# A change to a kernel

A Trainium2 kernel in raw Bass. Each change is traced through the code before it is run; then its result is given, and at the end why.

## The inputs

From the reference program:

~~~python
D_MODEL = 1024
BATCH = 1
SEQ = 512
DEPTH = 2
CHUNK = 64
N_META = 16
N_A_LAYERS = DEPTH // 2
N_B_LAYERS = DEPTH - N_A_LAYERS
CONV_W = 3
HEAD_DIM = 64
N_HEADS = D_MODEL // (2 * HEAD_DIM)
ROT_DIM = HEAD_DIM // 4
ROPE_THETA = 500000.0
Q_BLOCK = 128
N_GROUPS = 4
EXPERTS_PER_GROUP = 8
N_EXPERTS = N_GROUPS * EXPERTS_PER_GROUP
TOP_K = 2
D_EXPERT = 512
ROW_BLOCK = 128
EPS = 1e-6
kernel_name = "yoco_shortconv_diffattn_hiermoe"
_drawn_inputs = setup_inputs
def setup_inputs(seed: int = 0) -> dict:
    key = jax.random.key(seed)
    ks = jax.random.split(key, 24)
    d, f, e = D_MODEL, D_EXPERT, N_EXPERTS
    nrm = lambda k, shp, s: jax.random.normal(k, shp, jnp.float32) * s
    gain = lambda k, shp: 1.0 + 0.02 * jax.random.normal(k, shp, jnp.float32)
    return {
        "x": jax.random.normal(ks[0], (BATCH, SEQ, d), jnp.float32),
        "meta_tokens": nrm(ks[1], (N_META, d), 1.0),
        "a_norm": gain(ks[2], (N_A_LAYERS, d)),
        "a_w_in": nrm(ks[3], (N_A_LAYERS, d, 3 * d), d ** -0.5),
        "a_conv": nrm(ks[4], (N_A_LAYERS, CONV_W, d), CONV_W ** -0.5),
        "a_w_out": nrm(ks[5], (N_A_LAYERS, d, d), d ** -0.5),
        "kv_norm": gain(ks[6], (d,)),
        "w_kv": nrm(ks[7], (d, 2 * d), d ** -0.5),
        "b_norm": gain(ks[8], (N_B_LAYERS, d)),
        "b_w_q": nrm(ks[9], (N_B_LAYERS, d, d), d ** -0.5),
        "b_lambda": nrm(ks[10], (N_B_LAYERS, 4, HEAD_DIM), 0.1),
        "b_subln": gain(ks[11], (N_B_LAYERS, 2 * HEAD_DIM)),
        "b_w_out": nrm(ks[12], (N_B_LAYERS, d, d), d ** -0.5),
        "ffn_norm": gain(ks[13], (DEPTH, d)),
        "r_group": nrm(ks[14], (DEPTH, d, N_GROUPS), d ** -0.5),
        "r_group_b": nrm(ks[15], (DEPTH, N_GROUPS), 0.01),
        "r_expert": nrm(ks[16], (DEPTH, d, e), d ** -0.5),
        "r_expert_b": nrm(ks[17], (DEPTH, e), 0.01),
        "e_gate": nrm(ks[18], (DEPTH, e, d, f), d ** -0.5),
        "e_up": nrm(ks[19], (DEPTH, e, d, f), d ** -0.5),
        "e_down": nrm(ks[20], (DEPTH, e, f, d), f ** -0.5),
        "final_norm": gain(ks[21], (d,)),
    }
def setup_inputs(seed=0):
    import zlib
    import numpy as np
    out = dict(_drawn_inputs(seed))
    spreads = {}
    factors = {'b_norm': 3.684,
     'b_subln': 4.117,
     'r_group_b': 8.0,
     'r_expert_b': 3.019,
     'final_norm': 2.749}
    for name, (base, spread) in spreads.items():
        noise = np.random.default_rng([zlib.crc32(name.encode()), seed]).standard_normal(out[name].shape)
        drawn = base * np.exp(spread * noise) if base else spread * noise
        out[name] = __import__('jax').numpy.asarray(drawn.astype(out[name].dtype))
    for name, factor in factors.items():
        out[name] = (out[name] * factor).astype(out[name].dtype)
    return out
~~~

## The kernel

This version passes the check below. Parts that the changes do not touch are left out, as marked.

~~~python
import math
from contextlib import ExitStack
import concourse.bass as bass
from concourse import mybir
F32 = mybir.dt.float32
F32R = mybir.dt.float32r
U32 = mybir.dt.uint32
I32 = mybir.dt.int32
ALU = mybir.AluOpType
ACT = mybir.ActivationFunctionType
AX = mybir.AxisListType.X
P = 128
D = 1024
KC = D // P
SEQ, META = 512, 16
NX = SEQ // P
LEN = SEQ + META
HALF = LEN // 2
W = 512
FE = 512
FC = FE // P
G, EPG = 4, 8
E = G * EPG
HD, NH = 64, 8
ROT = HD // 4
EPS = 1e-6
LAM_INIT = 0.8 - 0.6 * math.exp(-0.3)
C = 64
NBLK = -(-LEN // C)
SPREAD = 1024
EMPTY = 4 * SPREAD
DH = D // 2
MAXMORE = 16
MORE_STEPS = 2 * MAXMORE + 4
RING = 6
# ... lines 36 to 42 stand in the diff
U_MOE = (U_MOE0, U_MOE1)
ORDER = ("gate", "up", "down")
assert all((U_MOE[l] + 3 * u) % RING < RING - 1 for l in range(2) for u in range(2))
QUARTERS = 4
S_IN, S_AOUT = 0, 3 * KC
S_KVQ = S_AOUT + 2 * QUARTERS
S_BOUT = S_KVQ + 6 * QUARTERS
T_OUT, T_KVQ, T_BOUT = NX + 1, 2 * (NX + 1), 3 * (NX + 1)
PAIRS = E // 2
CONST = {}
_at = 0
for _name, _n in (("ident", P), ("upper", P), ("ones", P), ("iota", E), ("iota100", EPG),
                  ("more", (NBLK - 1) * E), ("cos", 5 * ROT), ("sin", 5 * ROT), ("row", 10), ("slot", C), ("half", 1), ("head", 1), ("eps", 1), ("minus_half", NH)):
    CONST[_name] = (_at, _n)
    _at += _n
NCONST = _at
def rows(t):
    return P if t < NX else META
def cols(t):
    return (META + t * P, META + (t + 1) * P) if t < NX else (0, META)
class Tally:
    def __init__(self, eng, sem):
        self.eng, self.sem, self.n = eng, sem, 0
    def order(self, ins):
        ins.then_inc(self.sem, 1)
        self.n += 1
        self.eng.wait_ge(self.sem, self.n)
def build(nc, x, meta_tokens, a_norm, a_w_in, a_conv, a_w_out, kv_norm, w_kv, b_norm, b_w_q, b_lambda, b_subln,
          b_w_out, ffn_norm, r_group, r_group_b, r_expert, r_expert_b, e_gate, e_up, e_down, final_norm, table, out):
    with ExitStack() as ctx:
        def sb(name, shape, dt=F32):
            return ctx.enter_context(nc.sbuf_tensor(name, shape, dt))
        def sem(name):
            return ctx.enter_context(nc.semaphore(name))
        hn_dram = [nc.dram_tensor(f"hn_rows{l}", [(LEN, SEQ)[l], D], F32).ap() for l in range(2)]
        y_dram = [nc.dram_tensor(f"expert_rows{l}", [2 * SPREAD, D], F32).ap() for l in range(2)]
        hn_halves = [a.rearrange("r (a n) -> (r a) n", a=2) for a in hn_dram]
        y_halves = [a.rearrange("r (a n) -> (r a) n", a=2) for a in y_dram]
        with ExitStack() as names:
            parts = [names.enter_context(nc.sbuf_tensor(f"parts{i}", [P, n], F32R))
                     for i, n in enumerate([UNIT] * RING + [KC * LEN, KC * LEN, (NX + 1) * D, KC * LEN])]
        ring_parts, (act17_parts, front_parts, middle_parts, third_parts) = parts[:RING], parts[RING:]
        ring = sb("ring", [P, RING, UNIT])
        act17 = sb("act17", [P, KC * LEN])
        arena = sb("arena", [P, 2 * KC * LEN + (NX + 1) * D])
        h = sb("h", [P, NX + 1, D])
        nat = sb("nat", [P, 2, D])
# ... lines 90 to 100 left out
        gate = sb("gate", [P, 2, NX + 1])
# ... lines 102 to 105 left out
        counted = sb("counted", [1, E])
        n_more = sb("n_more", [1, 2])
        n_more_i = sb("n_more_i", [1, 1], I32)
        more_i = sb("more_i", [1, 2, MAXMORE], I32)
        small = sb("small", [P, 64])
        rope = sb("rope", [P, 16 * ROT])
        actT = act17[:, :].rearrange("p (k n) -> p k n", k=KC)
        y_out = act17[:, 0:2 * DH].rearrange("p (b n) -> p b n", b=2)
        xT = act17[:, 1024:2048].rearrange("p (b n) -> p b n", b=2)
        hT = act17[:, 2048:2560].rearrange("p (b n) -> p b n", b=2)
        silu = act17[:, 2560:3072].rearrange("p (b n) -> p b n", b=2)
        hidden = act17[:, 3072:3584].rearrange("p (b n) -> p b n", b=2)
        logit = act17[:, 0:180].rearrange("p (t n) -> p t n", t=NX + 1)
        chosen = act17[:, 192:512].rearrange("p (c n) -> p c n", n=E)
        work = act17[:, 512:832].rearrange("p (c n) -> p c n", n=E)
        member = act17[:, 832:1024].rearrange("p (c n) -> p c n", n=E)
        at_slot = act17[:, 2048:2048 + 10 * C].rearrange("p (c n) -> p c n", n=C)
        before = act17[:, 1024:1216].rearrange("p (c n) -> p c n", n=E)
        tab = act17[:, 1216:1216 + 3 * E].rearrange("p (c n) -> p c n", c=3)
        leg = act17[:, 1600:1640].rearrange("p (t n) -> p t n", n=EPG)
        hot = act17[:, 1640:1720].rearrange("p (k t n) -> p k t n", k=2, n=EPG)
        cand = act17[:, 1720:1760].rearrange("p (t n) -> p t n", n=EPG)
        rv = act17[:, 1760:1860].rearrange("p (c t) -> p c t", t=NX + 1)
        scan = act17[0:1, 0:(NBLK - 1) * E]
        spread = act17[0:1, 3072:3072 + (NBLK - 1) * E]
        kT = arena[:, 0:KC * LEN].rearrange("p (k n) -> p k n", k=KC)
# ... lines 132 to 137 stand in the diff
        dst_more = tail[:, 256:256 + (NBLK - 1) * E].bitcast(U32)
        row_of = tail[:, 512:832].rearrange("p (c n) -> p c n", n=E)
        rank_of = tail[:, 832:842]
        rank_b = tail[:, 842:852]
        tab_more = act17[:, 0:3 * 256].rearrange("p (c n) -> p c n", c=3)
        stage = knat[:, :, :].rearrange("p b n -> p (b n)")
        stage_r = stage[:, 0:2 * KC * (G + E)].rearrange("p (l n) -> p l n", l=2)
        stage_lam = stage[:, 576:832]
        stage_conv = stage[0:3 * KC, 832:960]
        va = KC * LEN
        c_gate = arena[:, va:va + 2 * LEN].rearrange("p (b n) -> p b n", b=2)
        cu = arena[:, va + 2 * LEN:va + 3 * LEN + 2]
        z = arena[:, va + 3 * LEN + 2:va + 4 * LEN + 2]
        chunks = lambda ap: ap.rearrange("p (k n) -> p k n", k=KC)
        act17_low = chunks(act17_parts[:, :])
        front_high = chunks(front_parts[:, :])
        third_part = chunks(third_parts[:, :])
        w_high = middle_parts[:, 4 * LEN + 2:4 * LEN + 2 + 2 * UNIT // 4].rearrange("p (b k n) -> p b k n", b=2, k=KC)
        qT = chunks(ring[:, U_QT % RING, :])
        prob = third[:, 0:6 * LEN].rearrange("p (b c n) -> p b c n", b=3, c=2)
        probT = (h[:, NX, 4 * P:8 * P], third[:, 6 * LEN:6 * LEN + 4 * P])
        metaT = third[:, 6 * LEN + 4 * P:6 * LEN + 6 * P].rearrange("p (b n) -> p b n", b=2)
        q_pad = h[:, NX, 0:4 * P].rearrange("p (b c n) -> p b c n", b=2, c=2)
        final_gain = knat[:, :, :].rearrange("p b n -> p (b n)")
        square = final_gain
        def y_in(t, k):
            if t == NX and k == 1:
                return square[0:META, :]
            return arena[0:rows(t), (2 * t + k) * D:(2 * t + k + 1) * D]
        def cst(name, r=P):
            a, n = CONST[name]
            return const[0:r, a:a + n]
        ident = cst("ident")
        ps = ctx.enter_context(nc.psum_tensor("ps", [P, 8, W], F32))
        flat = ps[:, :, :].rearrange("p b n -> p (b n)")
        x_landed = [sem(f"x_landed{t}") for t in range(NX + 1)]
        const_landed = sem("const_landed")
# ... lines 175 to 180 stand in the diff
        w_high_ready, w_low_ready = sem("w_high_ready"), sem("w_low_ready")
        act_high_ready, act_low_ready = sem("act_high_ready"), sem("act_low_ready")
        lam_ready, lam_exp = sem("lam_ready"), sem("lam_exp")
        squared = sem("squared")
        scaled = sem("scaled")
        rstd_ready = sem("rstd_ready")
        turned = [sem(f"turned{n}") for n in range(4)]
        turned_out = [sem(f"turned_out{n}") for n in range(4)]
        in_done, c_copied, u_taken, b_taken = sem("in_done"), sem("c_copied"), sem("u_taken"), sem("b_taken")
        out_done = sem("out_done")
        mixed = sem("mixed")
        logits_done = sem("logits_done")
        hn_stored = [[sem(f"hn_stored{l}{b}") for b in range(2)] for l in range(2)]
        shifted, exped = sem("shifted"), sem("exped")
        members, ranked = sem("members"), sem("ranked")
        placed, more_known = sem("placed"), sem("more_known")
        hidden_ready, hidden_turned = sem("hidden_ready"), sem("hidden_turned")
        tabled, rows_ready = sem("tabled"), sem("rows_ready")
        gathered = [[sem(f"gathered{l}{b}") for b in range(2)] for l in range(2)]
        scattered = [[sem(f"scattered{l}{b}") for b in range(2)] for l in range(2)]
        index_set = [sem(f"index_set{l}") for l in range(2)]
        x_turned, xT_ready = sem("x_turned"), sem("xT_ready")
        silu_ready, hT_ready = sem("silu_ready"), sem("hT_ready")
        y_ready = sem("y_ready")
        more_steps = [sem(f"more_steps{l}") for l in range(2)]
        more_index = [sem(f"more_index{l}") for l in range(2)]
        more_gathered, more_w_landed = [sem(f"more_gathered{l}") for l in range(2)], [sem(f"more_w_landed{l}") for l in range(2)]
        more_turned, more_xT = [sem(f"more_turned{l}") for l in range(2)], [sem(f"more_xT{l}") for l in range(2)]
        more_up, more_silu = [sem(f"more_up{l}") for l in range(2)], [sem(f"more_silu{l}") for l in range(2)]
# ... lines 210 to 212 left out
        more_hT, more_down = [sem(f"more_hT{l}") for l in range(2)], [sem(f"more_down{l}") for l in range(2)]
# ... lines 214 to 220 left out
        a_ready, a_turned, aT_copied, av_done = sem("a_ready"), sem("a_turned"), sem("aT_copied"), sem("av_done")
# ... lines 222 to 235 left out
        SPLITS = {i: n + 1 for n, i in enumerate(SPLIT_ORDER)}
# ... lines 237 to 241 left out
        ROT_JOBS = [p for p, j in enumerate(JOBS) if j[0] != "v"]
        STEPS = [(i, hh) for i in range(NX) for hh in range(NH)]
        def keys(i):
            return META + P * (i + 1)
        def score_view(n):
            i = STEPS[n][0]
            if i < NX - 1:
                return ps[:, 2 * (n % 2):2 * (n % 2) + 2, 0:keys(i)]
            return flat[:, 0:4 * W].rearrange("p (c n) -> p c n", c=2)[:, :, 0:keys(i)]
        MADE = {m + 1 for m in range(U_AOUT, U_MOE0, 2)} | {m + 1 for m in range(U_KVQ, U_QT, 2)} | {m + 1 for m in range(U_BOUT, U_MOE1, 2)} | {U_QT}
        def landing(n):
            return 16 * sum(m not in MADE for m in range(n % RING, n + 1, RING))
        def landed(eng, n):
            eng.wait_ge(ring_landed[n % RING], landing(n))
        def weight_piece(i):
            if i < S_AOUT:
                j, s = divmod(i, 3)
                n = U_IN + 3 * (j // 4) + s
                at = lambda ap: chunks(ap)[:, :, (j % 4) * P:(j % 4 + 1) * P]
                return at(ring[:, n % RING, :]), at(ring_parts[n % RING][:, :]), w_high[:, i % 2], n, None
            base, first = (U_AOUT, S_AOUT) if i < S_KVQ else (U_KVQ, S_KVQ) if i < S_BOUT else (U_BOUT, S_BOUT)
            f, q = divmod(i - first, QUARTERS)
            n = base + 2 * f
            a, b = q * UNIT // QUARTERS, (q + 1) * UNIT // QUARTERS
            return ring[:, n % RING, a:b], ring_parts[n % RING][:, a:b], ring_parts[(n + 1) % RING][:, a:b], n, n + 1
        def act_tile(i):
            group, t = divmod(i, NX + 1)
            a, b = cols(t)
            if group == 3:
                a, b = t * P, (t + 1) * P
            src = (actT, actT2, flat[:, 0:KC * P].rearrange("p (k n) -> p k n", k=KC), actT)[group]
            src = src[:, :, 0:rows(t)] if group == 2 else src[:, :, a:b]
            high = (front_high, front_high, third_part, front_high)[group][:, :, a:b]
# ... lines 275 to 282 stand in the diff
            eng.wait_ge(more_known, layer + 1)
            return eng.value_load(n_more_i[0:1, 0:1], min_val=0, max_val=MAXMORE)
        @block.sync
        def _(sp):
            free_at = {}
            def unit(n, src, **k):
                if n >= RING:
                    sp.wait_ge(unit_used, free_at[n % RING])
                free_at[n % RING] = n + 1
                sp.dma_start(ring[:, n % RING, :].rearrange("p (k n) -> p k n", **k), src).then_inc(ring_landed[n % RING], 16)
            def split_unit(n, src):
                unit(n, src, k=KC)
                free_at[(n + 1) % RING] = n + 2
            sp.dma_start(h[:, 0, :], x[0, 0:P, :]).then_inc(x_landed[0], 16)
            sp.dma_start(const[:, :], table).then_inc(const_landed, 16)
            sp.dma_start(gain[:, 0, :], a_norm[0].rearrange("(p k) -> p k", k=KC)).then_inc(const_landed, 16)
            for t in range(1, NX):
                sp.dma_start(h[:, t, :], x[0, t * P:(t + 1) * P, :]).then_inc(x_landed[t], 16)
            sp.dma_start(h[0:META, NX, :], meta_tokens).then_inc(x_landed[NX], 16)
            w_in = a_w_in[0].rearrange("(p k) n -> p k n", k=KC)
            for f in range(2):
                for s, part in enumerate((1, 2, 0)):
                    unit(U_IN + 3 * f + s, w_in[:, :, part * D + f * W:part * D + (f + 1) * W], k=KC)
            w_o = a_w_out[0].rearrange("(k p) n -> p k n", p=P)
            for f in range(2):
                split_unit(U_AOUT + 2 * f, w_o[:, :, f * W:(f + 1) * W])
            def expert_load(layer, part, ex, dst, landing):
                w = {"gate": e_gate, "up": e_up, "down": e_down}[part][layer, ex].rearrange("o a b -> (o a) b")
                if part == "down":
                    sp.dma_start(dst.rearrange("p (k n) -> p k n", k=FC), w.rearrange("(f p) n -> p f n", p=P)).then_inc(landing, 16)
                else:
                    sp.dma_start(dst.rearrange("p (a m) -> p a m", a=2),
# ... lines 315 to 333 stand in the diff
                    with sp.Fori(0, more) as b:
                        ex = sp.value_load(more_i[0:1, 1, bass.ds(b, 1)], min_val=0, max_val=E - 1)
                        sp.wait_ge(more_down[layer], b + 1)
                        for j, part in enumerate(ORDER):
                            expert_load(layer, part, bass.ds(ex, 1), more_w[:, j, :], more_w_landed[layer])
                sp.nop()
            experts(0)
            wkv = w_kv.rearrange("(p k) n -> p k n", k=KC)
            for f in range(4):
                if f == 1:
                    for t in range(NX + 1):
                        sp.wait_ge(y_landed[0][t], 32)
                split_unit(U_KVQ + 2 * f, wkv[:, :, f * W:(f + 1) * W])
            wq = b_w_q[0].rearrange("(p k) n -> p k n", k=KC)
            for f in range(2):
                split_unit(U_KVQ + 8 + 2 * f, wq[:, :, f * W:(f + 1) * W])
            free_at[U_QT % RING] = U_QT + 1
            wo = b_w_out[0].rearrange("(k p) n -> p k n", p=P)
            for f in range(2):
                split_unit(U_BOUT + 2 * f, wo[:, :, f * W:(f + 1) * W])
            experts(1)
            sp.wait_ge(o_ready, NX)
            sp.dma_start(final_gain, final_norm.partition_broadcast(P)).then_inc(final_landed, 16)
            for t in range(NX):
                sp.wait_ge(final_ready, t + 1)
                sp.dma_start(out[0, t * P:(t + 1) * P, :], nat[:, t % 2, :]).then_inc(stored[t % 2], 16)
            for b in range(2):
                sp.wait_ge(stored[b], 16 * NX // 2)
        @block.gpsimd
        def _(pool):
            def alone():
                pool.sem_inc(passed, 1)
            pool.wait_ge(param_landed, 16 * N_PARAM)
            for l in range(2):
# ... lines 368 to 374 left out
            def moe(layer):
# ... lines 376 to 382 left out
                def gather(b, column, n):
                    nc.gpsimd.tensor_copy(src_now[:, b:b + 1], src_row[:, bass.ds(column, 1)]).then_inc(index_set[layer], 1)
                    pool.wait_ge(index_set[layer], n + 1)
                    alone()
                    pool.indirect_dma_start(nat[:, b, 0:DH], None, hn_halves[layer], bass.IndirectOffsetOnAxis(src_now[:, b:b + 1], 0),
                                            bounds_check=2 * (LEN, SEQ)[layer] - 1, oob_is_err=False).then_inc(gathered[layer][b], 16)
                def pair(q, first, last):
                    for u in range(2):
                        n = q * 4 + 2 + 2 * u if not last else q * 4 + 2 + u
                        pool.wait_ge(y_ready, E * layer + q * 2 + u + 1)
                        if not first:
                            pool.wait_ge(scattered[layer][u], q * 16)
                        nc.gpsimd.tensor_copy(dst_now[:, u:u + 1], dst_row[:, bass.ds(q * 2 + u, 1)]).then_inc(index_set[layer], 1)
                        pool.wait_ge(index_set[layer], n + 1)
                        alone()
                        pool.indirect_dma_start(y_halves[layer], bass.IndirectOffsetOnAxis(dst_now[:, u:u + 1], 0), y_out[:, u, :], None,
                                                bounds_check=4 * SPREAD - 1, oob_is_err=False).then_inc(scattered[layer][u], 16)
                        if not last:
                            pool.wait_ge(x_turned, E * layer + q * 2 + u + 1)
                            gather(u, q * 2 + u + 2, n + 1)
                gather(0, 0, 0)
                gather(1, 1, 1)
                pair(0, True, False)
                with pool.Fori(1, PAIRS - 1) as q:
                    pair(q, False, False)
                pair(PAIRS - 1, False, True)
                for b in range(2):
                    pool.wait_ge(scattered[layer][b], 16 * PAIRS)
                more = load_more(pool, layer)
                with pool.If(more > 0):
                    pool.wait_ge(more_steps[layer], MORE_STEPS)
                    pool.wait_ge(more_rows[layer], 2)
                    with pool.Fori(0, more) as b:
                        column = pool.value_load(more_i[0:1, 0, bass.ds(b, 1)], min_val=0, max_val=(NBLK - 1) * E - 1)
                        nc.gpsimd.tensor_copy(src_now[:, 0:1], src_more[:, bass.ds(column, 1)]).then_inc(more_index[layer], 1)
                        nc.gpsimd.tensor_copy(dst_now[:, 0:1], dst_more[:, bass.ds(column, 1)]).then_inc(more_index[layer], 1)
                        pool.wait_ge(more_index[layer], b * 2 + 2)
                        alone()
                        pool.indirect_dma_start(nat[:, 0, 0:DH], None, hn_halves[layer], bass.IndirectOffsetOnAxis(src_now[:, 0:1], 0),
                                                bounds_check=2 * (LEN, SEQ)[layer] - 1, oob_is_err=False).then_inc(more_gathered[layer], 16)
                        pool.wait_ge(more_y[layer], b + 1)
                        alone()
                        pool.indirect_dma_start(y_halves[layer], bass.IndirectOffsetOnAxis(dst_now[:, 0:1], 0), y_out[:, 0, :], None,
# ... lines 426 to 440 left out
            for n, (i, hh) in enumerate(STEPS):
# ... lines 442 to 449 left out
            pool.wait_ge(q_padded, 2 * len(STEPS))
# ... lines 451 to 453 left out
        def _(act):
            step = Tally(act, act_step)
            for i, g in enumerate((ffn_norm[0], kv_norm, ffn_norm[1], b_norm[0])):
# ... lines 457 to 469 left out
            def root_mean_square(phase, t):
                r = rows(t)
                step.order(nc.scalar.activation(nat[0:r, t % 2, :], h[0:r, t, :], ACT.Square, scale=1.0 / math.sqrt(D),
# ... lines 473 to 483 left out
            def weight_high(i):
                src, _, high, n, n_high = weight_piece(i)
                landed(act, n)
                if n_high is None:
                    if i >= 2:
                        act.wait_ge(in_done, i - 1)
                elif n_high >= RING:
                    act.wait_ge(unit_used, n_high - RING + 1)
                if S_KVQ <= i < S_BOUT:
                    f, q = divmod(i - S_KVQ, QUARTERS)
                    for k in range(2):
                        part = src[:, k * W:(k + 1) * W]
                        nc.scalar.activation(part, part, ACT.Copy, scale=gain[:, 2 if f < 4 else 4, 2 * q + k:2 * q + k + 1]).then_inc(act_step, 1)
# ... lines 497 to 499 left out
            def act_high(i):
# ... lines 501 to 503 left out
                elif group == 1:
                    act.wait_ge(b_taken, KC)
# ... lines 506 to 518 left out
            weight_high(0)
            weight_high(1)
            for j in range(KC):
                weight_high(3 * j + 2)
                act.wait_ge(in_done, 3 * j + 1)
                if j >= 2:
                    act.wait_ge(u_taken, j - 1)
                g = 2 * ((3 * j) % 4)
                nc.scalar.copy(c_gate[:, j % 2, :].rearrange("p (a n) -> p a n", a=2), ps[:, g:g + 2, 0:HALF]).then_inc(c_copied, 1)
                for i in (3 * j + 3, 3 * j + 4):
                    if i < S_AOUT:
                        weight_high(i)
                for q in A_OUT_AT.get(j, ()):
                    weight_high(S_AOUT + q)
            act_high(T_OUT)
            for q in range(QUARTERS):
                weight_high(S_AOUT + QUARTERS + q)
            def moe(layer):
                for t in range(tiles_of(layer)):
                    if t + 1 < tiles_of(layer):
                        act_high((T_OUT, T_BOUT)[layer] + t + 1)
                    act.wait_ge(mixed, (NX + 1) * layer + t + 1)
                    norm_tile(1 + 2 * layer, t)
                for k in range(2):
                    act.wait_ge(shifted, 2 * layer + k + 1)
                    e_view = (cand[:, 0:tiles_of(layer), 0:G], rv[:, 3, 0:tiles_of(layer)])[k]
# ... lines 545 to 556 stand in the diff
                pair(0, True)
                with act.Fori(1, PAIRS) as q:
                    pair(q, False)
                more = load_more(act, layer)
                with act.If(more > 0):
                    act.wait_ge(scattered[layer][0], 16 * PAIRS)
                    with act.Fori(0, more) as b:
                        act.wait_ge(more_up[layer], b + 1)
                        nc.scalar.activation(silu[:, 0, :], ps[:, 2, 0:FE // 2], ACT.Silu).then_inc(more_silu[layer], 1)
                        act.wait_ge(more_h_turned[layer], b + 1)
                        nc.scalar.copy(hT[:, 0, :], ps[:, 4, 0:FE // 2]).then_inc(more_hT[layer], 1)
                        act.wait_ge(more_down[layer], b + 2)
                        nc.scalar.copy(y_out[:, 0, :], ps[:, 6, :]).then_inc(more_y[layer], 1)
                act.nop()
            moe(0)
            for q in range(QUARTERS):
                weight_high(S_KVQ + q)
            for t in range(NX + 1):
                act.wait_ge(combined[0], t + 1)
                norm_tile(2, t)
                act_high(T_KVQ + t)
                if t == 0:
                    act.wait_ge(lam_ready, 1)
                    nc.scalar.activation(lam[:, 2:4], lam[:, 0:2], ACT.Exp).then_inc(lam_exp, 1)
            for p, (kind, f, t) in enumerate(JOBS):
                r = rows(t)
# ... lines 583 to 587 left out
                else:
                    n = ROT_JOBS.index(p)
# ... lines 590 to 595 left out
            def copy_aT(n):
                i = STEPS[n][0]
                act.wait_ge(a_turned, n + 1)
                if n >= 2:
                    act.wait_ge(av_done, n - 1)
# ... lines 601 to 604 left out
            def copy_o(i):
                act.wait_ge(av_done, NH * (i + 1))
# ... lines 607 to 615 left out
            for n, (i, hh) in enumerate(STEPS):
# ... lines 617 to 629 left out
            for n in range(len(STEPS) - 2, len(STEPS)):
                copy_aT(n)
            copy_o(NX - 1)
            act.wait_ge(scores_done, 2 * len(STEPS))
# ... lines 634 to 641 left out
        def _(pe):
            mm = nc.tensor.matmul
            def turn(phase, t):
# ... lines 645 to 651 left out
                for k in range(KC):
                    last = nc.tensor.transpose(flat[:, k * P:k * P + r], nat[0:r, t % 2, k:D:KC], ident[0:r, 0:r])
# ... lines 654 to 661 left out
            for j in range(KC):
                for s in range(3):
# ... lines 664 to 666 left out
                    if g >= 4:
                        jj, ss = divmod(g - 4, 3)
                        pe.wait_ge((c_copied, u_taken, b_taken)[ss], jj + 1)
                    b = 2 * (g % 4)
                    _, low, high, _, _ = weight_piece(g)
                    for k in range(KC):
                        for i, (w, acts) in enumerate(((high, front_high), (high, act17_low), (low, front_high))):
# ... lines 674 to 677 left out
                    if j % 4 == 3:
                        pe.wait_ge(in_done, g + 1)
                        pe.sem_inc(unit_used, 1)
            def product(bank, high, low, n, first_piece):
                w_low, w_high = (chunks(ring_parts[m % RING][:, :]) for m in (n, n + 1))
                for k in range(KC):
                    if first_piece is not None and k % 2 == 0:
                        pe.wait_ge(w_low_ready, SPLITS[first_piece + k // 2])
                    for i, (x, w) in enumerate(((high, w_high), (high, w_low), (low, w_high))):
# ... lines 687 to 707 left out
            def gate_up(b, pair_w):
                for k in range(KC):
                    a, c = divmod(k, KC // 2)
                    x = xT[:, b, (2 * c + a) * C:(2 * c + a + 1) * C]
                    for f in range(2):
                        w = pair_w[:, :, k * FE + f * FE // 2:k * FE + (f + 1) * FE // 2]
                        last = mm(ps[f * C:(f + 1) * C, 2 + b, :].rearrange("p (g n) -> p g n", g=2), x, w, start=(k == 0), stop=(k == KC - 1))
                return last
# ... lines 716 to 725 left out
            def down(b, w):
                for f in range(FC):
                    a, c = divmod(f, 2)
                    for o in range(2):
                        last = mm(ps[o * C:(o + 1) * C, 6 + b, :], hT[:, b, (2 * c + a) * C:(2 * c + a + 1) * C],
                                  w[:, f * D + o * DH:f * D + (o + 1) * DH], start=(f == 0), stop=(f == FC - 1))
                return last
# ... lines 733 to 736 left out
                                  start=(n == 0), stop=(n == 2 * nt - 1))
                return last
            def moe(layer):
                nt = tiles_of(layer)
                ph = 1 + 2 * layer
                for t in range(nt):
                    out_proj(layer, t)
                    if t == nt - 1:
                        pe.wait_ge(out_done, (NX + 1) * layer + nt)
                        pe.sem_inc(unit_used, 4)
                    if t == 0:
                        pe.wait_ge(params_ready, 4)
                    if t >= 1:
                        turn(ph, t - 1)
                    if t >= 2:
                        logits(layer, t - 2)
                turn(ph, nt - 1)
                logits(layer, nt - 2)
                logits(layer, nt - 1)
                pe.wait_ge(members, layer + 1)
                span = (nt + 1) * E
                mm(ps[:, 3, 0:span], cst("upper"), member[:, 0:nt + 1, :].rearrange("p t e -> p (t e)"), start=True, stop=False)
                mm(ps[:, 3, 0:span], cst("ones"), before[:, 0:nt + 1, :].rearrange("p t e -> p (t e)"), start=False, stop=True
                   ).then_inc(ranked, 1)
                pe.wait_ge(placed, layer + 1)
# ... lines 762 to 782 stand in the diff
                with pe.Fori(1, PAIRS - 1) as q:
                    pair(q, False, False)
                pair(PAIRS - 1, False, True)
                more = load_more(pe, layer)
                with pe.If(more > 0):
                    pe.wait_ge(y_ready, E * layer + E)
                    pe.sem_inc(more_down[layer], 1)
                    for b in range(1, NBLK):
                        pe.wait_ge(more_hot[layer], b)
                        table_rows((b - 1) * E, nt).then_inc(more_tabled[layer], 1)
                    with pe.Fori(0, more) as b:
                        pe.wait_ge(more_gathered[layer], b * 16 + 16)
                        turn_block(0).then_inc(more_turned[layer], 1)
                        pe.wait_ge(more_xT[layer], b + 1)
                        pe.wait_ge(more_w_landed[layer], b * 48 + 48)
                        gate_up(0, more_w[:, 0:2, :]).then_inc(more_up[layer], 1)
                        pe.wait_ge(more_hidden[layer], b + 1)
                        turn_hidden(0).then_inc(more_h_turned[layer], 1)
                        pe.wait_ge(more_hT[layer], b + 1)
                        down(0, more_w[:, 2, :]).then_inc(more_down[layer], 1)
                pe.nop()
            moe(0)
            def project(p):
                kind, f, t = JOBS[p]
                r = rows(t)
                u = p // 5 if kind != "q" else 4 + f
                if p >= 4:
                    pe.wait_ge(proj_copied, p - 3)
                if p <= NX:
                    pe.wait_ge(act_low_ready, T_KVQ + t + 1)
                _, high, low = act_tile(T_KVQ + t)
                last = product(ps[0:r, 4 + p % 4, :], high, low, U_KVQ + 2 * u, S_KVQ + u * QUARTERS if t == 0 else None)
                last.then_inc(proj_done, 1)
                if t == (NX - 1 if kind == "q" else NX):
                    pe.wait_ge(proj_done, p + 1)
                    pe.sem_inc(unit_used, 2)
            def turn_rot(n):
                _, f, t = JOBS[ROT_JOBS[n]]
                r = rows(t)
                pe.wait_ge(roped, n + 1)
                if n >= 2:
                    pe.wait_ge(rot_copied, n - 1)
                for c in range(4):
                    last = nc.tensor.transpose(ps[:, 2 + n % 2, c * P:c * P + r], knat[0:r, n % 2, c * P:(c + 1) * P], ident[0:r, 0:r])
                last.then_inc(rot_turned, 1)
            turn(2, 0)
            turn(2, 1)
            nrot = 0
# ... lines 831 to 840 left out
            def scores(n):
                i, hh = STEPS[n]
# ... lines 843 to 854 left out
            def turn_a(n):
                i = STEPS[n][0]
# ... lines 857 to 862 left out
            def weigh(n):
                i, hh = STEPS[n]
# ... lines 865 to 871 left out
                last.then_inc(av_done, 1)
# ... lines 873 to 879 left out
            last_n = len(STEPS) - 1
            for n in range(len(STEPS) + 3):
                if n <= last_n:
                    scores(n)
                if n == last_n:
                    pe.sem_inc(unit_used, 1)
# ... lines 886 to 898 left out
        def _(dve):
# ... lines 900 to 938 left out
            for j in range(KC):
# ... lines 940 to 948 left out
                order(v.tensor_scalar(z, cu[:, 0:LEN], conv[:, j:j + 1], None, ALU.mult))
                for k in (1, 2):
                    order(v.scalar_tensor_tensor(z, cu[:, k:k + LEN], conv[:, k * KC + j:k * KC + j + 1], z, ALU.mult, ALU.add))
# ... lines 952 to 957 left out
                v.tensor_tensor(halves(actT2[:, j, :]), halves(z), ps[:, b:b + 2, 0:HALF], ALU.mult).then_inc(b_taken, 1)
                dve.wait_ge(b_taken, j + 1)
# ... lines 960 to 962 left out
            def first_max(vals, n, width, top, index, onehot):
# ... lines 964 to 968 left out
                order(v.tensor_reduce(index, tmp, AX, ALU.min))
                order(v.tensor_tensor(onehot, iota, bcast(index, width, 2), ALU.is_equal))
            def moe(layer):
# ... lines 972 to 998 left out
                ex = cand[:, 0:nt, 0:G]
                v.tensor_tensor(ex, L[:, :, 0:G], bcast(gtop, G, 2), ALU.subtract).then_inc(shifted, 1)
# ... lines 1001 to 1011 left out
                for k, ik in enumerate((i0, i1)):
# ... lines 1013 to 1042 left out
                order(v.tensor_reduce(psum_g, ex, AX, ALU.add))
# ... lines 1044 to 1048 left out
                order(v.tensor_tensor(gate[:, 0, 0:nt], pg, den, ALU.mult))
                order(v.tensor_tensor(gate[:, 1, 0:nt], gate[:, 0, 0:nt], e1, ALU.mult))
# ... lines 1051 to 1065 left out
                def pair(q, last):
                    for u in range(2):
                        dve.wait_ge(silu_ready, E * layer + q * 2 + u + 1)
                        v.tensor_tensor(hidden[:, u, :], silu[:, u, :], ps[:, 2 + u, FE // 2:], ALU.mult).then_inc(hidden_ready, 1)
                        if not (last and u == 1):
                            dve.wait_ge(x_turned, E * layer + q * 2 + u + 2)
                            take_x(1 - u).then_inc(xT_ready, 1)
                dve.wait_ge(x_turned, E * layer + 1)
                take_x(0).then_inc(xT_ready, 1)
                with dve.Fori(0, PAIRS - 1) as q:
                    pair(q, False)
                pair(PAIRS - 1, True)
                dve.wait_ge(more_known, layer + 1)
                more = load_more(dve, layer)
                with dve.If(more > 0):
                    dve.wait_ge(scattered[layer][0], 16 * PAIRS)
                    dve.wait_ge(scattered[layer][1], 16 * PAIRS)
# ... lines 1083 to 1107 left out
                    with dve.Fori(0, more) as b:
# ... lines 1109 to 1113 left out
            def combine(layer, t):
                r = rows(t)
                dve.wait_ge(y_landed[layer][t], 32)
                order(v.scalar_tensor_tensor(h[0:r, t, :], y_in(t, 0), gate[0:r, 0, t:t + 1], h[0:r, t, :], ALU.mult, ALU.add))
                v.scalar_tensor_tensor(h[0:r, t, :], y_in(t, 1), gate[0:r, 1, t:t + 1], h[0:r, t, :], ALU.mult, ALU.add
# ... lines 1119 to 1150 left out
            for p in range(len(JOBS)):
                if p in ROT_JOBS:
                    n = ROT_JOBS.index(p)
# ... lines 1154 to 1162 left out
            def maxima(n):
                i = STEPS[n][0]
# ... lines 1165 to 1173 left out
            def difference(n):
                k = keys(STEPS[n][0])
# ... lines 1176 to 1196 left out
            for n in range(len(STEPS)):
# ... lines 1198 to 1208 left out
            difference(len(STEPS) - 1)
# ... lines 1210 to 1252 left out
def kernel(**inputs):
# ... lines 1254 to 1265 left out
    args.append(nc.dram_tensor("out", (1, SEQ, D), F32, kind="ExternalOutput").ap())
# ... lines 1267 to 1269 left out
~~~

## The check

Each version is built for the chip and then run in the instruction-level simulator with its race detector on. The run must end, and the outputs must be finite and agree with the reference within bounds. A version can fail by a data race, a semaphore race, a deadlock, NaN or inf, wrong values, a read of memory that it has not written, or a refusal by the build. The simulator fills memory that was never written with NaN and refuses most reads of bytes that still belong to an earlier tile. The race detector takes semaphore waits and drains, with what follows from them, as order. Queue order serves between TensorE's matmuls and transposes, except in the row-tile case below; on another engine it does not order a compute instruction's write after an earlier compute instruction's read, whatever the distance. It also counts as data races, when nothing orders them, two engines on one PSUM bank and 32-partition quadrant, reads included; two matmuls from different row tiles of one tiling mode into one bank and quadrant; and two Pool instructions in which different Q7 cores both read or both write the same 16 partitions, the cores being counted from each operand's start partition. A wait on an engine's compute instruction covers its earlier compute instructions. Most reads of SBUF or PSUM bytes last written under another tensor's name are refused, padding included.

## Change 1, to the kernel above

~~~diff
--- before.py
+++ after.py
@@ -36,7 +36,7 @@
 UNIT = KC * W
 U_IN, U_AOUT = 0, 6
 U_MOE0 = U_AOUT + 4
-U_KVQ = U_MOE0 + 3 * E
+U_KVQ = U_MOE0 + 3 * (E - 1)
 U_QT = U_KVQ + 12
 U_BOUT = U_QT + 1
 U_MOE1 = U_BOUT + 4
@@ -132,6 +132,8 @@
         V = arena[:, KC * LEN:KC * LEN + 5 * D].rearrange("p (t n) -> p t n", n=D)
         third = arena[:, KC * LEN + 5 * D:]
         actT2 = third.rearrange("p (k n) -> p k n", k=KC)
+        lead_w = arena[:, 0:2 * KC * LEN].rearrange("p (u n) -> p u n", u=2)[:, :, 0:UNIT]
+        lead_down = arena[:, KC * LEN + 5 * D:KC * LEN + 5 * D + UNIT]
         more_w = arena[:, 0:3 * UNIT].rearrange("p (u n) -> p u n", u=3)
         tail = arena[:, 3 * UNIT:]
         src_more = tail[:, 0:(NBLK - 1) * E].bitcast(U32)
@@ -175,6 +177,7 @@
         param_landed = sem("param_landed")
         ring_landed = [sem(f"ring_landed{s}") for s in range(RING)]
         unit_used = sem("unit_used")
+        lead_landed, lead_down_landed, lead_used = sem("lead_landed"), sem("lead_down_landed"), sem("lead_used")
         passed = sem("passed")
         dve_step, act_step = sem("dve_step"), sem("act_step")
         params_ready, conv_turned, conv_ready = sem("params_ready"), sem("conv_turned"), sem("conv_ready")
@@ -275,8 +278,8 @@
             low = (act17_low, third_part, act17_low, act17_low)[group][:, :, a:b]
             return src, high, low
         def expert_unit(layer, q, u, part):
-            n = U_MOE[layer] + 3 * u + ORDER.index(part)
-            return n % RING, landing(n) + 16 * q
+            n = U_MOE[layer] + 3 * (1 - u) + ORDER.index(part)
+            return n % RING, landing(n) + 16 * q - (0 if u else 16)
         def bcast(ap, n, at):
             return ap.unsqueeze(at).to_broadcast([*ap.shape[:at], n, *ap.shape[at:]])
         def load_more(eng, layer):
@@ -315,19 +318,35 @@
                                  w.rearrange("(a p c) n -> p a (c n)", a=2, c=KC // 2)).then_inc(landing, 16)
             def experts(layer):
                 done = {"gate": 2, "up": 2, "down": 3}
-                def pair(q, first):
+                def load(e, part, wait):
+                    q, u = e
+                    n = U_MOE[layer] + 3 * u + ORDER.index(part)
+                    sp.wait_ge(unit_used, free_at[n % RING] if wait is None else wait)
+                    expert_load(layer, part, bass.ds(q * 2 + 1 + u, 1), ring[:, n % RING, :], ring_landed[n % RING])
+                    free_at[n % RING] = U_MOE[layer] + 3 * (E - 2 - u) + done[part]
+                def pair(q):
                     for u in range(2):
-                        for j, part in enumerate(ORDER):
-                            n = U_MOE[layer] + 3 * u + j
-                            if first:
-                                sp.wait_ge(unit_used, free_at[n % RING])
-                            else:
-                                sp.wait_ge(unit_used, q * 6 + (U_MOE[layer] - 6 + 3 * u + done[part]))
-                            expert_load(layer, part, bass.ds(q * 2 + u, 1), ring[:, n % RING, :], ring_landed[n % RING])
-                            free_at[n % RING] = U_MOE[layer] + 3 * (E - 2 + u) + done[part]
-                pair(0, True)
-                with sp.Fori(1, PAIRS) as q:
-                    pair(q, False)
+                        for part in ORDER:
+                            load((q, u), part, q * 6 + (U_MOE[layer] - 6 + 3 * u + done[part]))
+                load((0, 0), "gate", None)
+                load((0, 0), "up", None)
+                if layer == 0:
+                    sp.wait_ge(b_taken, KC)
+                else:
+                    sp.wait_ge(av_done, len(STEPS))
+                    expert_load(layer, "down", bass.ds(0, 1), lead_down, lead_down_landed)
+                expert_load(layer, "up", bass.ds(0, 1), lead_w[:, 1, :], lead_landed)
+                sp.wait_ge(unit_used, U_MOE[layer])
+                expert_load(layer, "gate", bass.ds(0, 1), lead_w[:, 0, :], lead_landed)
+                if layer == 0:
+                    expert_load(layer, "down", bass.ds(0, 1), lead_down, lead_down_landed)
+                load((0, 0), "down", None)
+                for part in ORDER:
+                    load((0, 1), part, None)
+                with sp.Fori(1, PAIRS - 1) as q:
+                    pair(q)
+                for part in ORDER:
+                    load((PAIRS - 1, 0), part, (PAIRS - 1) * 6 + U_MOE[layer] - 6 + done[part])
                 more = load_more(sp, layer)
                 with sp.If(more > 0):
                     sp.wait_ge(more_steps[layer], MORE_STEPS)
@@ -545,12 +564,18 @@
                     nc.scalar.activation(e_view, e_view, ACT.Exp).then_inc(exped, 1)
                 def pair(q, first):
                     for u in range(2):
-                        base = U_MOE[layer] + 3 * u
-                        act.wait_ge(unit_used, q * 6 + base + 2)
+                        base, lead = U_MOE[layer] + 3 * (u - 1), first and u == 0
+                        if lead:
+                            act.wait_ge(lead_used, 2 * layer + 1)
+                        else:
+                            act.wait_ge(unit_used, q * 6 + base + 2)
                         nc.scalar.activation(silu[:, u, :], ps[:, 2 + u, 0:FE // 2], ACT.Silu).then_inc(silu_ready, 1)
                         act.wait_ge(hidden_turned, E * layer + q * 2 + u + 1)
                         nc.scalar.copy(hT[:, u, :], ps[:, 4 + u, 0:FE // 2]).then_inc(hT_ready, 1)
-                        act.wait_ge(unit_used, q * 6 + base + 3)
+                        if lead:
+                            act.wait_ge(lead_used, 2 * layer + 2)
+                        else:
+                            act.wait_ge(unit_used, q * 6 + base + 3)
                         if not first:
                             act.wait_ge(scattered[layer][u], q * 16)
                         nc.scalar.copy(y_out[:, u, :], ps[:, 6 + u, :]).then_inc(y_ready, 1)
@@ -762,21 +787,33 @@
                 table_rows(0, nt).then_inc(tabled, 1)
                 def pair(q, first, last_pair):
                     for u in range(2):
-                        (gs, gv), (us, uv), (ds, dv) = (expert_unit(layer, q, u, part) for part in ("gate", "up", "down"))
-                        pe.wait_ge(ring_landed[gs], gv)
-                        pe.wait_ge(ring_landed[us], uv)
-                        pe.wait_ge(xT_ready, E * layer + q * 2 + u + 1)
-                        gate_up(u, ring[:, gs:us + 1, :]).then_inc(unit_used, 2)
+                        lead = first and u == 0
+                        (gs, gv), (us, uv), (ds, dv) = (expert_unit(layer, q, u, part) for part in ORDER)
+                        if lead:
+                            pe.wait_ge(lead_landed, 32 * (layer + 1))
+                            pe.wait_ge(xT_ready, E * layer + 1)
+                            gate_up(0, lead_w).then_inc(lead_used, 1)
+                        else:
+                            pe.wait_ge(ring_landed[gs], gv)
+                            pe.wait_ge(ring_landed[us], uv)
+                            pe.wait_ge(xT_ready, E * layer + q * 2 + u + 1)
+                            gate_up(u, ring[:, gs:us + 1, :]).then_inc(unit_used, 2)
                         if not (last_pair and u == 1):
                             pe.wait_ge(gathered[layer][1 - u], q * 16 + 16 * (1 + u))
                             turn_block(1 - u).then_inc(x_turned, 1)
                         pe.wait_ge(hidden_ready, E * layer + q * 2 + u + 1)
                         turn_hidden(u).then_inc(hidden_turned, 1)
-                        pe.wait_ge(ring_landed[ds], dv)
+                        if lead:
+                            pe.wait_ge(lead_down_landed, 16 * (layer + 1))
+                        else:
+                            pe.wait_ge(ring_landed[ds], dv)
                         if not first:
                             pe.wait_ge(y_ready, E * layer + q * 2 + u - 1)
                         pe.wait_ge(hT_ready, E * layer + q * 2 + u + 1)
-                        down(u, ring[:, ds, :]).then_inc(unit_used, 1)
+                        if lead:
+                            down(0, lead_down).then_inc(lead_used, 1)
+                        else:
+                            down(u, ring[:, ds, :]).then_inc(unit_used, 1)
                 pe.wait_ge(gathered[layer][0], 16)
                 turn_block(0).then_inc(x_turned, 1)
                 pair(0, True, False)
~~~

### Trace

1. The diff, hunk by hunk.
   - U_KVQ: 106 becomes 10+93=103, so U_QT=115, U_BOUT=116, U_MOE1=120.
   - Views: `lead_w` is arena columns 0:4096 and 4224:8320. `lead_down` is arena 9344:13440.
   - Three semaphores are added: `lead_landed`, `lead_down_landed`, `lead_used`.
   - `expert_unit`: ring unit index is shifted by one expert.
   - SP `experts`: expert 0 goes to the arena, experts 1..31 to the ring.
   - Act `pair`: thresholds are shifted, and the lead expert uses `lead_used`.
   - PE `pair`: the lead expert reads the lead buffers.

2. Constants. The assert asks (U_MOE+3u)%6<5. 10 and 13 give 4 and 1; 120 and 123 give 0 and 3. It holds, and each gate/up pair is adjacent in the ring. Made units are 7, 9, 104..114 even, 115, 117 and 119; `landing` leaves them out symbolically. `unit_used` runs 6 after the input product, 10 after out_proj, 10+93=103 after the experts, 115 after KVQ, 116 after QT and 120 after BOUT, which equals U_MOE1.

3. SP ring loads. Ring index r=2q+u holds expert r+1. The first trips are r=0 and r=1, the loop q=1..14 gives r=2..29, and the tail gives r=30, expert 31: 31 loads. For q=1, u=0, gate, layer 0 the wait is 6+(10-6+0+2)=12, the count after r=0's gate_up. For q=14, u=1, down it is 84+4+3+3=94; r=27 ends at 10+81+3=94. The final gate waits 90+4+2=96, and r=28 gives 10+84+2=96. `free_at` for u=0 ends at 10+90+done (r=30), and for u=1 at 10+87+done (r=29). These are consistent.

4. PE and Act thresholds. Expert 1 (q=0,u=1) takes n=10 and landing(10). Expert 2 (q=1,u=0) takes n=13 and landing(13)+16-16, its first landing. Expert 30 (q=15,u=0) is r=29, and landing(13)+224 is the 15th load of that slot. Act for q=0,u=1 waits 12, and for q=1,u=0 it waits 6+7+2=15=10+3+2. The lead waits are 1 and 2 in layer 0 and 3 and 4 in layer 1, matching two PE increments per layer. `lead_landed` reaches 32 then 64 only when both DMAs are complete, as the Trainium skill's DMA page requires by waiting for the full count.

5. Does SP block anything that PE needs? In layer 0 it waits `b_taken` 8 after the A_OUT units have been issued, then `unit_used` 10, which out_proj supplies. In layer 1 slot 1 waits for 116, given at the last scores step; `av_done` then follows without further SP work, and 120 comes from the output projection, whose weights are already issued. KVQ unit 103 uses slot 1 and waits 10+87+2=99, reachable. No cycle appears.

6. Lead up region, 4224:8320. In layer 0 it covers `c_gate` 4224:5280, `cu` 5280:5810, `z` 5810:6338 and `w_high` 6338:8386. `b_taken` 8 follows DVE's last use of z, and the last DVE product reads the last input-product banks, so PE has finished the w_high reads. In layer 1 it is V, and `av_done` 32 follows the last weigh. This closes.

7. Lead gate region, 0:4096. It is front_high, read by PE in out_proj. SP waits `unit_used` >= U_MOE, which PE raises after `out_done` nt. This closes in both layers. The moving operand `pair_w[:, :, k * FE + ...]` has step 4224 in its second dimension, within one partition row, and is legal.

8. Lead down region, 9344:13440. Its first users in layer 0 are actT2 and third_part, whose readers finish before `unit_used` 10. In layer 1 they are third_part again, then prob, `probT[1]` and metaT; weigh is last, under `av_done`. The earlier tenants are ordered.

9. Are there tenants during routing? `tail = arena[:, 3 * UNIT:]` starts at 12288. `src_more` is 12288:12544, `dst_more` 12544:12800, `row_of = tail[:, 512:832]` is 12800:13120, `rank_of` is 13120:13130 and `rank_b` 13130:13140. All lie inside 9344:13440. The overlap is 1152 columns, of which the last 300 are unused by the named views.

10. When are they live? `table_rows` is called for block 0 before the pairs (`table_rows(0, nt).then_inc(tabled, 1)`) and again in the more branch (`table_rows((b - 1) * E, nt)`). Its matmuls run n=0..2*nt-1, ten values in layer 0, matching the 10 columns of at_slot and of `row_of`. The body that names its operands and the DVE lines writing `row_of` and `rank_of` are left out. The printed layout still constrains them. The act17 sources (chosen 192:512, work 512:832, member 832:1024, before 1024:1216) are overwritten during the experts by y_out 0:1024 and xT 1024:2048, while the more branch still needs ranks and rows. `tail` sits beyond `more_w`, where such values survive. So `row_of` and `rank_of` are naturally produced in routing, before `placed`, and kept.

11. Does anything order them against the lead_down DMA? In layer 0 the DMA is issued after `unit_used` 10, when routing still lies ahead, and it transfers 2 MiB. `lead_down_landed` is waited on only by PE, inside the first pair, after `table_rows(0, nt)` has been issued. The printed DVE part is untouched and has no wait on that semaphore. DVE's write of `row_of` and the DMA's write of columns 12800:13120 therefore have no order between them, nor does PE's block-0 read of `row_of`.

12. Layer 1 repeats this: the DMA is issued after `av_done` and DVE's routing writes follow with no landing wait. Even if the DMA had landed earlier, routing would overwrite part of the down weights that `down(0, lead_down)` reads: within w columns 3456:3786 of 4096, chunk f=3. Values would be wrong too, but the unordered pair comes first.

13. Could the tail be touched only in the more branch? There DVE waits `scattered[layer][0]` at 256, long after PE used lead_down, so that reading would be safe. It would need the ranks held in some unseen buffer. The names and the block-0 call of the shared routine make this less likely.

14. Forecast. Ring counts, thresholds and the front and middle lead regions close. The third region overlaps `row_of` and `rank_of`, with nothing printed ordering DMA against DVE and PE. A data race in layer 0 is expected first; wrong expert-0 values would be the later consequence. The remaining doubt is in the omitted routing lines.

Verdict before the run: it fails with a data race (chance of passing: 17 in 100).

### Result

The version failed with a data race.

~~~text
RaceCondition: Single-core race (core 0)
WRITE(arena) without proper synchronization with prior op WRITE(arena) that updates lead_down_landed to 16, but this WRITE only waited on lead_down_landed >= 0. The prior op is SDMA packets on HWDGE queue of SP (qSPDynamicHW) engines 0,1,2,3,4,5,6,7,8,9,10,11,12,13,14,15 (#19 on engine 0).
Prior Instruction I-77 :  SP DMACopy out=[dt.float32@arena_set+9344:[[13568, 128], [1024, 4], [1, 1024]]] in=[dt.float32@in_e_down_set:[[1024, 128], [131072, 4], [1, 1024]]] queue=qSPDynamicHW mode=Copy oob_is_err=True cce_op=AluOpType.bypass single_packet=False ant_dge_precooked=True  update:S[lead_down_landed]+=16
Current Instruction I-6610 : DVE TensorTensor out=[dt.float32@arena_set+12800:[[13568, 128], [1, 160]]] in=[dt.float32@act17_set+192:[[4224, 128], [1, 160]], dt.float32@const_set+840:[[925, 128], [1, 5], [0, 32]]] op=AluOpType.mult  update:S[dve_step]++1
~~~

## Trying a fix

Step 11 found it: the SP copy into arena 9344, adding 16 to `lead_down_landed`, is unordered with the DVE write of 160 columns at 12800, `row_of`. `lead_down` must clear 12800:13140; starting at 8320, directly after `lead_w`, keeps every early load.

~~~diff
--- before.py
+++ after.py
@@ -134,5 +134,5 @@
         actT2 = third.rearrange("p (k n) -> p k n", k=KC)
         lead_w = arena[:, 0:2 * KC * LEN].rearrange("p (u n) -> p u n", u=2)[:, :, 0:UNIT]
-        lead_down = arena[:, KC * LEN + 5 * D:KC * LEN + 5 * D + UNIT]
+        lead_down = arena[:, KC * LEN + UNIT:KC * LEN + 2 * UNIT]
         more_w = arena[:, 0:3 * UNIT].rearrange("p (u n) -> p u n", u=3)
         tail = arena[:, 3 * UNIT:]
~~~

The buffer becomes 8320:12416, clear of `row_of`, `rank_of` and `rank_b`. It still covers 128 columns of `src_more`, likely written only in the more branch, after the `scattered` waits. The new columns 8320:9344 held the end of `w_high` and `V[:, 4]`, which `b_taken` and `av_done` close. A left-out routing tenant there, or a later fault in layer 1 that the first race hid, remains possible; passing is more likely. Chance of passing: 77 in 100.

The patched version passed the check.

The pass confirms that the moved buffer races with nothing in the run, without a chip; it does not show whether `more > 0` occurred. The patch cures the fault by disjoint bytes, adds no order and gives up no load. "must clear 12800:13140" is too strict: giving the views cut from `tail` other free bytes would also serve. That `src_more` is written only in the more branch was a guess at left-out lines. The try also did not list `y_in(NX, 0)`, which takes 8192:9216 after the experts of layer 0; the run raised no race there, but the lines that load it are left out.

## Why change 1 failed

The rule, which the message shows broken: a write to bytes that a DMA also writes must be ordered after that DMA's completion, directly or through another engine's wait, or be finished before the DMA is issued, or use other bytes. Before the change no expert load went there during routing, and `more_w` ended where `tail` began.

A chip would be harmed (not run): if the DMA lands first, routing overwrites weights that `down(0, lead_down)` reads; if last, the row values are lost.

The trace in hindsight. The forecast was right. Steps 9 and 11 decided it. Recounted and in agreement: 103, 115, 116 and 120 for the units, 94, 96 and 99 for the waits, the 1152-column overlap, and weight columns 3456:3786. Steps 10, 11 and 13 rested on left-out DVE lines for when `row_of` is written, and on the unseen `table_rows` body for PE's read. The result settles the first: I-6610 is that write, and its input begins at `act17` column 192, `chosen`. PE's read stays unshown. The overwritten weights of step 12 cannot occur in the patched version, where `lead_down` ends at 12416, below `row_of`; ordering routing after the landing alone would have left them.

To carry over. When a load is hoisted ahead of routing into a reused arena, list in columns every view over its range, including small scratch views cut from a `tail`. Where a view is written before the consumer is done, or holds values still needed after the DMA's issue, give the two separate bytes or issue the load after the view's last use: a wait for the landing orders the writes but does not keep the loaded data.
